# A change to a kernel

A Trainium2 kernel in Tile. Each change is traced through the code before it is run; then its result is given, and at the end why.

## The inputs

From the reference program:

~~~python
D_MODEL = 2048
BATCH = 1
SEQ = 512
DEPTH = 1
HEAD_DIM = 128
N_HEADS_A = 8
N_HEADS_B = 8
D_A = N_HEADS_A * HEAD_DIM
D_B = N_HEADS_B * HEAD_DIM
D_MIX = D_A + D_B
Q_RANK = 512
IDX_HEADS = 16
IDX_DIM = 64
TOPK_MAX = 256
N_BUCKETS = 32
MAX_DISTANCE = 128
Q_BLOCK = 128
N_GROUPS = 4
EXPERTS_PER_GROUP = 8
N_EXPERTS = N_GROUPS * EXPERTS_PER_GROUP
EXPERT_TOPK = 2
D_EXPERT = 512
MOE_BLOCK = 128
N_MOD = 6
EPS = 1e-6
IN_COLS = (Q_RANK, HEAD_DIM, HEAD_DIM, IDX_DIM, IDX_HEADS, D_B, D_B, D_B)
D_IN = sum(IN_COLS)
kernel_name = "hymba_dsa_stickbreak_hmoe_layer"
_drawn_inputs = setup_inputs
def setup_inputs(seed: int = 0) -> dict:
    key = jax.random.key(seed)
    ks = jax.random.split(key, 24)
    f = jnp.float32
    nrm = lambda k, shape, s: jax.random.normal(k, shape, f) * s
    L, D = DEPTH, D_MODEL
    return {
        "x": nrm(ks[0], (BATCH, SEQ, D), 1.0),
        "c": nrm(ks[1], (BATCH, D), 1.0),
        "w_mod": nrm(ks[2], (L, D, N_MOD * D), 0.5 * D ** -0.5),
        "b_mod": nrm(ks[3], (L, N_MOD * D), 0.02),
        "ln1_g": 1.0 + nrm(ks[4], (L, D), 0.02),
        "w_in": nrm(ks[5], (L, D, D_IN), D ** -0.5),
        "q_norm_g": 1.0 + nrm(ks[6], (L, Q_RANK), 0.02),
        "w_q_up": nrm(ks[7], (L, Q_RANK, D_A + IDX_HEADS * IDX_DIM), Q_RANK ** -0.5),
        "q_gain": 1.0 + nrm(ks[8], (L, HEAD_DIM), 0.02),
        "k_gain": 1.0 + nrm(ks[9], (L, HEAD_DIM), 0.02),
        "rel_bias": nrm(ks[10], (N_BUCKETS, N_HEADS_A), 0.5),
        "gn_a": 1.0 + nrm(ks[11], (L, D_A), 0.02),
        "gn_b": 1.0 + nrm(ks[12], (L, D_B), 0.02),
        "w_out": nrm(ks[13], (L, D_MIX, D), D_MIX ** -0.5),
        "ln2_g": 1.0 + nrm(ks[14], (L, D), 0.02),
        "router_g": nrm(ks[15], (L, D, N_GROUPS), D ** -0.5),
        "router_e": nrm(ks[16], (L, D, N_EXPERTS), D ** -0.5),
        "w_gate": nrm(ks[17], (L, N_EXPERTS, D, D_EXPERT), D ** -0.5),
        "w_up": nrm(ks[18], (L, N_EXPERTS, D, D_EXPERT), D ** -0.5),
        "w_down": nrm(ks[19], (L, N_EXPERTS, D_EXPERT, D), D_EXPERT ** -0.5),
    }
def setup_inputs(seed=0):
    import zlib
    import numpy as np
    out = dict(_drawn_inputs(seed))
    spreads = {}
    factors = {'ln1_g': 4.006,
     'q_norm_g': 4.74,
     'q_gain': 8.0,
     'k_gain': 8.0,
     'gn_a': 8.0,
     'gn_b': 7.873,
     'ln2_g': 4.507}
    for name, (base, spread) in spreads.items():
        noise = np.random.default_rng([zlib.crc32(name.encode()), seed]).standard_normal(out[name].shape)
        drawn = base * np.exp(spread * noise) if base else spread * noise
        out[name] = __import__('jax').numpy.asarray(drawn.astype(out[name].dtype))
    for name, factor in factors.items():
        out[name] = (out[name] * factor).astype(out[name].dtype)
    return out
~~~

## The kernel

This version passes the check below. Parts that the changes do not touch are left out, as marked.

~~~python
import math
from contextlib import ExitStack
import numpy as np
import concourse.bass as bass
import concourse.tile as tile
from concourse import mybir
from concourse.bass import ds
from concourse._compat import with_exitstack
F32 = mybir.dt.float32
F32R = mybir.dt.float32r
BF = mybir.dt.bfloat16
I32 = mybir.dt.int32
AF = mybir.ActivationFunctionType
OP = mybir.AluOpType
AX = mybir.AxisListType
PSUM = bass.MemoryType.PSUM
P = 128
S = 512
D = 2048
HD = 128
NA = 848
NE = 32
EPS = 1e-6
NEG = -1e30
SEL = -3e38
CAP = 64
V_SC1, V_SH1, V_SC2, V_SH2, V_LN1, V_LN2, V_C = (16 * i for i in range(7))
V_QN, V_QG, V_KG, V_GA, V_GB = 112, 116, 117, 118, 126
NV = 134
C_ID, C_US, C_CM, C_SK, C_EI, C_D8, C_D4, C_K, C_T = 0, 128, 256, 384, 400, 432, 440, 444, 508
NC_ = 516
AWAY = 4096
ORDER = ("B0", "B4", "Q2", "Q3", "Q0", "Q1", "B1", "B3", "B5")
SEGS = ("B0 B4 Q2 Q3", "Q0 Q1 B1", "B3", "B5", "O0 O1", "O2 O3 O4 O5")
MODS = (5, 7, 4, 11, 4, 30)
RATES = (1.2, 1.4, 1.1, 1.5, 0.6, 0.95, 0.2, 0.8, 0.65)
ROOM = (3, 3, 4)
PRE = 3
FAR = ("B0",)
SHARE = 6
CUT = (1280, 1280, 1536, 768)
class Lanes:
    def __init__(self, n):
        self.q, self.owed, self.k = [[] for _ in range(n)], 0.0, 0
    def add(self, lane, *gs):
        self.q[lane] += gs
    def tick(self, n=1.0):
        self.owed += n * len(self.q)
        while self.owed >= 1:
            self.owed -= 1
            q = self.q[self.k]
            self.k = (self.k + 1) % len(self.q)
            if q and next(q[0], StopIteration) is StopIteration:
                q.pop(0)
    def until(self, cond):
        while not cond():
            self.tick()
    def drain(self):
        self.until(lambda: not any(self.q))
@with_exitstack
def tile_hybrid_layer(ctx: ExitStack, tc, A, out, dbg=None):
# ... lines 62 to 65 left out
    sm = ctx.enter_context(tc.tile_pool(name="sm", bufs=1))
    big = ctx.enter_context(tc.tile_pool(name="big", bufs=23))
    ps = ctx.enter_context(tc.tile_pool(name="ps", bufs=4, space=PSUM))
    ctx.enter_context(tc.manual_schedule())
    def slot(shape, dt=F32, name="b"):
        t = big.tile(shape, dt, name=name, tag="b")
        return t
    def bank(tag, name, dt=F32):
        t = ps.tile([P, 512], dt, name=name, tag=tag)
        return t
    V, G, T, SC, Q = nc.vector, nc.gpsimd, nc.tensor, nc.scalar, nc.sync
    def act(o, i, f=AF.Copy, **kw):
        return SC.activation(o, i, f, **kw)
    def mm(o, l, r, start, stop, skip=False):
        return T.matmul(o, l, r, start=start, stop=stop, skip_group_check=skip)
    def debug(name, ap):
        if dbg is not None and name in dbg:
            G.dma_start(dbg[name], ap)
    def k2(shape, name, dt=F32):
        t = sm.tile(shape, dt, name=name, tag="k2", bufs=4)
        return t
    vecs = sm.tile([P, NV], F32, name="vecs")
    cst = sm.tile([P, NC_], F32, name="cst")
    ohd = k2([32, 384], "ohd")
    relb = sm.tile([32, 8], F32, name="relb")
    Q.dma_start(vecs, A["vecs"])
    xt = []
    def load_x(c):
        t = slot([P, 4, S], name=f"xt{c}")
        for e in range(2):
            Q.dma_start(t[:, 2 * e:2 * e + 2], xT.rearrange("(c e p j) t -> c e p j t", c=4, e=2, j=2)[c, e])
        xt.append(t)
# ... lines 98 to 101 left out
    one1 = sm.tile([P, 1], F32, name="one1")
    V.memset(one1, 1.0)
    mone1 = sm.tile([P, 1], F32, name="mone1")
    V.memset(mone1, -1.0)
    ones, mones = (t.to_broadcast([P, P]) for t in (one1, mone1))
    eps = sm.tile([P, 1], F32, name="eps")
    V.memset(eps, EPS)
    negU = sm.tile([P, P], F32, name="negU")
    cmask = cst[:, C_CM:C_CM + 128]
    ustrict = cst[:, C_US:C_US + 128]
    identb = sm.tile([P, P], BF, name="identb")
    smaskb = sm.tile([P, P], BF, name="smaskb")
    nc.scalar.preload_act_table_set("natural_log_exp_and_others")
    sil = sm.tile([P, 16], F32, name="sil")
# ... lines 116 to 119 left out
    def rstd(o, i, n):
        act(o, i, AF.Ln, scale=1.0 / n, bias=eps)
        act(o, o, AF.Exp, scale=-0.5)
        t = sm.tile(list(o.shape), F32, name="rt", tag="tmp", bufs=3)
        V.scalar_tensor_tensor(t, i, n * EPS, o, op0=OP.add, op1=OP.mult)
        V.scalar_tensor_tensor(t, t, 1.0 / n, o, op0=OP.mult, op1=OP.mult)
        V.tensor_scalar(t, t, -0.5, 1.5, op0=OP.mult, op1=OP.add)
        V.tensor_tensor(o, o, t, op=OP.mult)
# ... lines 128 to 136 left out
    CUTS = {SC2: CUT[0], SH2: CUT[1], G1: CUT[2], G2: CUT[3]}
    BCOL = 848
# ... lines 139 to 164 left out
    PIECES = tuple((256 * d, 256, 8) for d in range(8))
    items = []
    def halves(w):
        return [w] if w[0] == "A" else [w + (0,), w + (1,)]
# ... lines 169 to 177 left out
    def spread(ws, n):
        ws = [p for w in ws for p in halves(w)]
        for k, w in enumerate(ws):
            items.append(w)
            for _ in range(n * (k + 1) // len(ws) - n * k // len(ws)):
                items.append(later.pop(0))
    work = {n: [("B", int(n[1]), c) for c in range(4)] if n[0] == "B" else [("Q", int(n[1]))] for n in ORDER}
    OSEG = ((0, 0, 2), (1, 0, 2), (0, 2, 4), (1, 2, 4), (2, 0, 4), (3, 0, 4))
    work.update({f"O{k}": [("O", c, q) for q in range(a, b)] for k, (c, a, b) in enumerate(OSEG)})
    seg = [sum((work[n] for n in names.split()), []) for names in SEGS]
    for ws, n in zip(seg, MODS):
        spread(ws, n)
    n_phase1 = len(items)
    for n in range(NE // 2):
        items += [(k, 2 * n + r, c) for k in "gud" for c in range(4) for r in range(2)]
    raw, begun, n_loaded = {}, set(), 0
    def load_to(n):
        nonlocal n_loaded
        while n_loaded < min(n, len(items)):
            it = items[n_loaded]
            n_loaded += 1
            if it[0] in "BQO":
                it = it[:-1]
                if it in begun:
                    continue
                begun.add(it)
            ap, shape = src(it)
            t = slot(shape, name="w_" + "_".join(map(str, it)))
            if it[0] == "B":
                for e in range(2):
                    Q.dma_start(t[:, e], ap[:, e])
            else:
                Q.dma_start(t, ap)
            raw[it] = t
    deferred = []
    def later_run():
        for d in deferred:
            d[0] -= 1
        while deferred and deferred[0][0] <= 0:
            deferred.pop(0)[1]()
    modc = sm.tile([P, 64], F32, name="modc")
    a1, sh1, a2, sh2 = (modc[:, 16 * i:16 * i + 16] for i in range(4))
    accs, rowv = {}, {}
    def gemv(acc, w, s, cut, first):
        lo, hi = slice(0, cut), slice(cut, acc.shape[-1])
        if first:
            V.tensor_scalar(acc[:, lo], w[:, lo], s, None, op0=OP.mult)
            act(acc[:, hi], w[:, hi], AF.Identity, scale=s)
        else:
            V.scalar_tensor_tensor(acc[:, lo], w[:, lo], s, acc[:, lo], op0=OP.mult, op1=OP.add)
            act(w[:, hi], w[:, hi], AF.Identity, scale=s)
            G.tensor_tensor(acc[:, hi], acc[:, hi], w[:, hi], op=OP.add)
# ... lines 230 to 253 left out
    def first_cols(c):
        o, n, _ = PIECES[c]
        return n // 256, slice(o // 128, (o + n) // 128)
    def turned(v, c):
        pb = accs.pop((v, c))
        e, k = first_cols(c)
        row = sm.tile([P, 256 * e], F32, name="row", tag="tmp", bufs=3)
# ... lines 261 to 272 left out
    def sh1_done(c):
        pb, acc = bank("at", f"sh1{c}"), accs.pop((SH1, c))
        e, k = first_cols(c)
        l = acc.rearrange("p (m q j) -> p m j q", m=e, j=2)
        for m in range(e):
            for j in range(2):
                for q in range(4):
                    qs = slice(32 * q, 32 * q + 32)
                    mm(pb[qs, 2 * m + j:2 * m + j + 1], l[:, m, j, qs], one1, True, True)
        V.tensor_tensor(sh1[:, k], pb[:, :2 * e], vecs[:, V_SH1 + k.start:V_SH1 + k.stop], op=OP.add)
# ... lines 283 to 301 left out
    def split(src_t, shape, name):
        h, l = slot(shape, F32R, name=name + "H"), slot(shape, F32R, name=name + "L")
        act(h, src_t)
        V.tensor_tensor(l, src_t, h.bitcast(F32), op=OP.subtract)
        return h, l
    def make_h(c, j):
        if j == 0:
            hH.append(slot([P, 4, S], F32R, name=f"h{c}H"))
            hL.append(slot([P, 4, S], F32R, name=f"h{c}L"))
        k = 4 * c + j
        t, h = xt[c][:, j], hH[c][:, j]
        act(t, t, AF.Identity, scale=a1[:, k:k + 1], bias=sh1[:, k:k + 1])
        act(h, t)
        V.tensor_tensor(hL[c][:, j], t, h.bitcast(F32), op=OP.subtract)
        if j == 3:
            debug(f"hH{c}", hH[c].bitcast(F32))
            debug(f"hL{c}", hL[c].bitcast(F32))
    HL, low_eng = {}, [V]
    def w_chunk(it):
        if it[0] == "A":
            HL[it] = split(raw.pop(it), [P, 2, NA], "wa")
            return
        h = it[-1]
        w = raw.pop(it[:-1]) if h else raw[it[:-1]]
        t = slot([P, 2, 2, 512], F32R, name="hl")
        s = w[:, h] if it[0] == "B" else w[:, 2 * h:2 * h + 2]
        act(t[:, 0], s)
        low_eng[0].tensor_tensor(t[:, 1], s, t[:, 0].bitcast(F32), op=OP.subtract)
        HL[it] = (t[:, 0], t[:, 1])
    AHEAD, LAG = 3, 2
    n_done = 0
    def advance(it, lag):
        nonlocal n_done
        target = it if isinstance(it, int) else items.index(it)
        while n_done <= target:
            load_to(n_done + 1 + AHEAD)
            cur = items[n_done]
            n_done += 1
            if cur[0] == "m":
                mod_chunk(*cur[1:], lag)
            else:
                w_chunk(cur)
        load_to(n_done + AHEAD)
    rb = sm.tile([P, S], F32, name="rb", tag="rb", bufs=2)
    pss = bank("at", "xss")
    for c in range(4):
        load_x(c)
    AHEAD = 6
    load_to(6)
    for c in range(4):
        sq = slot([P, 4, S], name=f"xsq{c}")
        act(sq, xt[c], AF.Square)
        sr = sm.tile([P, S], F32, name="sqr", tag="tmp", bufs=3)
# ... lines 355 to 357 left out
    def times_rb(c, js, eng):
        for j in js:
            eng.tensor_tensor(xt[c][:, j], xt[c][:, j], rb, op=OP.mult)
# ... lines 361 to 366 left out
    b31 = sm.tile([8, 1], F32, name="b31")
# ... lines 368 to 372 left out
    dram = ctx.enter_context(tc.tile_pool(name="dram", bufs=1, space=bass.MemoryType.DRAM))
    bd = dram.tile([8, 384], F32, name="bd")
# ... lines 375 to 395 left out
    def three(o, l, r, first, last):
        mm(o, l[0], r[0], first, False, True)
        mm(o, l[0], r[1], False, False, True)
        mm(o, l[1], r[0], False, last, True)
    def add_to(o, pb, first):
        if first:
            act(o, pb)
        else:
            V.tensor_tensor(o, o, pb, op=OP.add)
    def piece(d):
# ... lines 406 to 409 left out
        A, B = ({e: HL.pop(k + (e,)) for e in es} for k in (("A", c), ("B", 2, c)))
        first, last = d == 0, d == len(PIECES) - 1
        def w(W, j, cs):
            return [t[:, j % 2, cs] for t in W[j // 2]]
        def h(j, ts=slice(0, S)):
            return hH[c][:, j, ts], hL[c][:, j, ts]
# ... lines 416 to 469 left out
    def first_main():
        for it in early:
            advance(it, 0)
            yield
        yield from range(3 - PRE)
        for h in range(2):
            advance((ORDER[0][0], int(ORDER[0][1]), 0, h), 0)
            yield
# ... lines 478 to 488 left out
    AHEAD = 3
    ksq = sm.tile([P, S], F32, name="ksq", tag="tmp", bufs=3)
    act(ksq, kp, AF.Square)
    cqH, cqL = [], []
    def chain_a():
# ... lines 494 to 501 left out
        kd = sm.tile([P, 4, 2, 64], F32, name="kd", tag="tmp", bufs=3)
# ... lines 503 to 505 left out
        rc = sm.tile([P, S], F32, name="rc", tag="rb", bufs=2)
        rk = sm.tile([P, S], F32, name="rk", tag="rb", bufs=2)
# ... lines 508 to 519 left out
        kq = sm.tile([P, 1], F32, name="kq")
# ... lines 521 to 534 left out
    rq = sm.tile([P, 2, 4, 4], F32, name="rq")
# ... lines 536 to 588 left out
    def q_norm(n):
        pq = bank("at", "qss")
        for i in range(4):
            sq = sm.tile([P, S], F32, name="qsq", tag="tmp", bufs=3)
            act(sq, qa[n][:, i], AF.Square)
            yield
            for tt in range(4):
                mm(pq[:, 4 * i + tt:4 * i + tt + 1], sq[:, 128 * tt:128 * tt + 128], one1, True, True)
        rstd(rq[:, n], pq[:, :16].rearrange("p (i t) -> p i t", i=4), HD)
        yield
        rq_done[n] = True
# ... lines 600 to 602 left out
    def index(i):
        W = 128 * (i + 1)
# ... lines 605 to 607 left out
        for hh in range(16):
# ... lines 609 to 612 left out
            rt = sm.tile([P, S], F32, name="rt", tag="tmp", bufs=3)
# ... lines 614 to 618 left out
    def topk(i):
        while not indexed[i]:
            yield
        W = 128 * (i + 1)
        acc = sel[i]
        for r in range(16):
            m8 = sm.tile([P, 8], F32, name="m8", tag="m8", bufs=2)
# ... lines 626 to 631 left out
    def dsa(i, hp):
        W = 128 * (i + 1)
# ... lines 634 to 639 left out
        nm = sm.tile([P, 6], F32, name="nm", tag="nm", bufs=2)
# ... lines 641 to 718 left out
    def stick_pv(h, buf):
# ... lines 720 to 728 left out
        else:
            t = sm.tile([P, S], F32, name="sqt", tag="tmp", bufs=3)
# ... lines 731 to 736 left out
    def room():
        return ROOM[0] if len(todo) > 4 else ROOM[1] if dsa_left[0] else ROOM[2] if h_left[0] > 2 else 5
    def sticks(left=0):
        while stick_left[0] > left:
            if weighed and vb_done[weighed[0][0] // 4]:
                yield from stick_pv(*weighed.pop(0))
            elif len(todo) > left and opened[0] < room() and kb_done[todo[0] // 4] and qb_done[todo[0] // 4]:
                yield from stick(todo.pop(0))
            else:
                yield
    stick_left = [8]
    oS = {}
    def norm_o(n, o, gn):
        while (dsa_left, stick_left)[n][0]:
            yield
        if n == 0:
            ss = [k2([P, S], "ssa")]
            act(ss[0], o[0][:, 0], AF.Square)
            for h in range(1, 8):
                sq = sm.tile([P, S], F32, name="osq", tag="tmp", bufs=3)
                act(sq, o[h // 4][:, h % 4], AF.Square)
                G.tensor_tensor(ss[0], ss[0], sq, op=OP.add)
                yield
        else:
            ss = ssb[:1]
            V.tensor_tensor(ss[0], ssb[0], ssb[1], op=OP.add)
        yield
        pb = bank("at", f"on{n}")
        for g, sq in enumerate(ss):
            mm(pb, ones, sq, g == 0, g == len(ss) - 1)
        r = sm.tile([P, S], F32, name=f"ro{n}", tag="rb", bufs=2)
        yield
        rstd(r, pb, 1024)
        yield
        for g in range(2):
            while not h_left[0] <= 2:
                yield
            h, l = (slot([P, 4, S], F32R, name=f"o{n}{g}{z}") for z in "HL")
            for hh in range(5):
                if hh < 4:
                    k = gn + 4 * g + hh
                    V.scalar_tensor_tensor(o[g][:, hh], o[g][:, hh], vecs[:, k:k + 1], r, op0=OP.mult, op1=OP.mult)
                    act(h[:, hh], o[g][:, hh])
                if hh:
                    i = hh - 1
                    V.tensor_tensor(l[:, i], o[g][:, i], h[:, i].bitcast(F32), op=OP.subtract)
                    if i % 2:
                        yield
            oS[n, g] = h, l
            debug(f"o{n}{g}", o[g])
    h_left = [4]
    lanes = Lanes(4)
    main = []
    for n in ORDER:
        main += [(n[0], int(n[1])) + (c, h) if n[0] == "B" else (n[0], int(n[1]), h)
                 for c in range(4 if n[0] == "B" else 1) for h in range(2)]
    def steps(name, rate):
        for it in (it for it in main if it[0] + str(it[1]) == name):
            advance(it, LAG)
            nx = main.index(it) + (2 if name in FAR else 1)
            if nx < len(main):
                advance(main[nx], LAG)
            for _ in (main_b if it[0] == "B" else main_q)(*it[1:]):
                lanes.tick(rate)
            later_run()
    lanes.add(0, chain_a())
    lanes.add(1, make_tb())
    steps("B0", 0.5)
    lanes.drain()
    lanes.add(2, sticks(4))
    lanes.add(3, sticks(4))
    steps("B4", RATES[0])
    steps("Q2", RATES[0])
    steps("Q3", RATES[0])
    low_eng[0] = G
    lanes.add(0, index(1), index(2), index(3), sticks())
    lanes.add(1, topk(1), topk(2), topk(3), norm_o(0, qa, V_GA))
    steps("Q0", RATES[1])
    steps("Q1", RATES[1])
    lanes.add(2, *(dsa(i, hp) for i in range(4) for hp in (0, 2)), sticks())
    lanes.add(3, *(dsa(i, hp) for i in range(4) for hp in (1, 3)), sticks(), norm_o(1, qb, V_GB))
    steps("B1", RATES[2])
    steps("B3", RATES[3])
    low_eng[0] = V
    steps("B5", RATES[4])
    lanes.until(lambda: (0, 1) in oS)
    x_v = x.rearrange("(t p) d -> p t d", p=P)
    out_v = out.rearrange("(t p) d -> p t d", p=P)
    x1 = []
    ssx = sm.tile([P, 4, 4], F32, name="ssx")
    Rs = slot([P, 2, 16, 36], name="router")
    R0, R3 = Rs[:, 0], Rs[:, 1]
    G.dma_start(R0, A["router"].rearrange("p (j n) -> p j n", j=16))
    rowb = sm.tile([P, 36], F32, name="rowb")
    rt = [None]
    oneb = sm.tile([P, 1], BF, name="oneb")
    tokv = sm.tile([P, 4, 5], BF, name="tokv")
    def router_b():
        V.tensor_copy(identb, ustrict)
        V.tensor_copy(oneb, one1)
        V.tensor_copy(tokv[:, :, 0:2].rearrange("p t n -> p n t"),
                      cst[:, C_T:C_T + 8].rearrange("p (n t) -> p n t", n=2))
        pb = bank("at", "rowb")
        for j in range(16):
            mm(pb[:, :36], sh2[:, j:j + 1].to_broadcast([P, P]), R0[:, j], j == 0, j == 15)
        V.tensor_copy(rowb, pb[:, :36])
    def router_w():
        V.tensor_tensor(R3, R0, a2[:, :, None].to_broadcast([P, 16, 36]), op=OP.mult)
        rt[0] = bank("at", "router")
    def main_o(c, q, h, start, stop):
        wH, wL = HL.pop(("O", c, q, h))
        if start:
            mbanks["b"] = [bank("mm", f"O{c}{i}") for i in range(4)]
        if q == 0 and h == 0:
            xc = slot([P, 4, 512], name=f"x1_{c}")
            Q.dma_start(xc, x_v[:, :, 512 * c:512 * c + 512])
            x1.append(xc)
        pm = mbanks["b"]
        oH, oL = oS[q // 2, q % 2]
        for t in range(4):
            ts = slice(128 * t, 128 * t + 128)
            for jj in range(2):
                j = 2 * h + jj
                first, last = start and jj == 0, stop and jj == 1
                mm(pm[t], oH[:, j, ts], wH[:, jj], first, False)
                mm(pm[t], oH[:, j, ts], wL[:, jj], False, False)
                mm(pm[t], oL[:, j, ts], wH[:, jj], False, last)
            if (c, q, h) == (3, 3, 1):
                add_up(c, t, pm, V)
                keep(c, t)
                if t:
                    turn(c, t - 1)
                if t > 1:
                    route(c, t - 2)
            yield
        if stop:
            if c == 3:
                turn(c, 3)
                route(c, 2)
                route(c, 3)
                V.tensor_reduce(rs, ssx, axis=AX.X, op=OP.add)
                rstd(r2, rs, D)
            while len(deferred) > (2 if c == 3 else 0):
                later_run()
            if c < 3:
                for t in range(4):
                    add_up(c, t, pm, G)
                if q == 3:
                    keep(c)
                    lanes.add(0, resid(c))
    r2, rs = (sm.tile([P, 4], F32, name=n) for n in ("r2", "rs"))
    x1T = {}
    def add_up(c, t, pm, eng):
        tmp = sm.tile([P, S], F32, name="mix", tag="tmp", bufs=3)
        V.tensor_tensor(tmp, pm[t], rowv[G1][:, 512 * c:512 * c + 512], op=OP.mult)
        eng.tensor_tensor(x1[c][:, t], x1[c][:, t], tmp, op=OP.add)
    x1d = dram.tile([S, D], F32, name="x1d")
    def keep(c, t=None):
        ts = slice(0, 4) if t is None else slice(t, t + 1)
        G.dma_start(x1d.rearrange("(t p) d -> p t d", p=P)[:, ts, 512 * c:512 * c + 512], x1[c][:, ts])
    def turn(c, t):
        pt = bank("at", "x1t")
        for j in range(4):
            T.transpose(pt[:, 128 * j:128 * j + 128], x1[c][:, t].rearrange("p (k j) -> p j k", j=4)[:, j], ident)
        x1T[t] = sm.tile([P, S], F32, name="x1T", tag="rb", bufs=2)
        jk = sm.tile([P, S], F32, name="jk", tag="tmp", bufs=3)
        if (c, t) == (3, 3):
            act(jk, x1[c][:, t], AF.Square, accum_out=ssx[:, t, c:c + 1])
            act(x1T[t], pt)
        else:
            act(x1T[t], pt)
            act(jk, x1[c][:, t], AF.Square, accum_out=ssx[:, t, c:c + 1])
    def route(c, t):
        for j in range(4):
            mm(rt[0][:, 36 * t:36 * t + 36], x1T[t][:, 128 * j:128 * j + 128], R3[:, 4 * c + j],
               c == 0 and t == 0 and j == 0, c == 3 and t == 3 and j == 3, True)
    def resid(c):
        if c == 0:
            router_w()
        if c == 2:
            router_b()
        for t in range(5):
            if t < 4:
                turn(c, t)
            if t:
                route(c, t - 1)
            yield
        debug(f"x1_{c}", x1[c])
    seg_of = {("O", c, q, h): k for k, (c, a, b) in enumerate(OSEG) for q in range(a, b) for h in range(2)}
    main_os = list(seg_of)
    ends = {("O", c, b - 1, 1) for c, a, b in OSEG}
    starts = {("O", c, a, 0) for c, a, b in OSEG}
    for k, it in enumerate(main_os):
        if it == ("O", 0, 2, 0):
            lanes.until(lambda: (1, 1) in oS)
        if k == len(main_os) - 1:
            advance(n_phase1 - 1, 1)
            lanes.drain()
            xg = [slot([P, D], name="xg0")]
            G.memset(xg[0], 0.0)
        advance(main_os[min(k + 1, len(main_os) - 1)], LAG)
        for _ in main_o(*it[1:], it in starts, it in ends):
            lanes.tick(RATES[5 + min(seg_of[it], 3)])
        if k < len(main_os) - 1:
            later_run()
    lanes.drain()
    load_to(n_phase1 + 16)
    def st(shape, name):
        return sm.tile(shape, F32, name=name)
    lgt = k2([P, 4, 36], "lgt")
    V.tensor_tensor(lgt, rt[0][:, :144].rearrange("p (t e) -> p t e", t=4), r2[:, :, None].to_broadcast([P, 4, 36]),
                    op=OP.mult)
    V.tensor_tensor(lgt, lgt, rowb[:, None, :].to_broadcast([P, 4, 36]), op=OP.add)
    debug("lgt", lgt)
    gl, le = lgt[:, :, 0:4], lgt[:, :, 4:36].rearrange("p t (g e) -> p t g e", g=4)
    scratch, used = k2([P, 512], "scratch"), [0]
    def part(shape):
        n, o = math.prod(shape[1:]), used[0]
        used[0] += n
        v = scratch[:, o:o + n]
        return v if len(shape) == 2 else v.rearrange("p (a b) -> p a b", a=shape[1])
    def bc(v, n):
        return v[:, :, None].to_broadcast([P, 4, n])
    def exps(o, i, m, n, name):
        z = part([P, 4])
        V.tensor_tensor(o, i, bc(m, n), op=OP.subtract)
        act(o, o, AF.Exp)
        V.tensor_reduce(z, o, axis=AX.X, op=OP.add)
        V.reciprocal(z, z)
        return z
    def first_max(oh, m, i, order, n, name):
        V.reduce_max(out=m, in_=i, axis=AX.X)
        V.tensor_tensor(oh, i, bc(m, n), op=OP.is_equal)
        V.tensor_tensor(oh, oh, order[:, None, :].to_broadcast([P, 4, n]), op=OP.mult)
        w = part([P, 4])
        V.reduce_max(out=w, in_=oh, axis=AX.X)
        V.tensor_tensor(oh, oh, bc(w, n), op=OP.is_equal)
    slotk = cst[:, C_SK:C_SK + 16]
    pg, ohg, mg = part([P, 4, 4]), part([P, 4, 4]), part([P, 4])
    d4, d8 = cst[:, C_D4:C_D4 + 4], cst[:, C_D8:C_D8 + 8]
    first_max(ohg, mg, gl, d4, 4, "fmg")
    tmp = sm.tile([P, 4, 4, 8], F32, name="lsel", tag="tmp", bufs=3)
    V.tensor_tensor(tmp, le, ohg[:, :, :, None].to_broadcast([P, 4, 4, 8]), op=OP.mult)
    l8, p8 = part([P, 4, 8]), part([P, 4, 8])
    V.tensor_reduce(l8, tmp.rearrange("p t g e -> p t e g"), axis=AX.X, op=OP.add)
    oh1, oh2, m1, m2 = part([P, 4, 8]), part([P, 4, 8]), part([P, 4]), part([P, 4])
    first_max(oh1, m1, l8, d8, 8, "fm1")
    V.scalar_tensor_tensor(p8, oh1, NEG, l8, op0=OP.mult, op1=OP.add)
    first_max(oh2, m2, p8, d8, 8, "fm2")
    ohu = part([P, 4, 8])
    V.tensor_tensor(ohu, oh1, oh2, op=OP.add)
    M, Mu = k2([P, 2, 4, 32], "M"), sm.tile([P, 4, 32], BF, name="Mu")
    def spread_out(o, oh):
        V.tensor_tensor(o.rearrange("p t (g e) -> p t g e", g=4), ohg[:, :, :, None].to_broadcast([P, 4, 4, 8]),
                        oh[:, :, None, :].to_broadcast([P, 4, 4, 8]), op=OP.mult)
    spread_out(Mu, ohu)
    pp = bank("at", "pos")
    mm(pp[:, :128], identb, Mu.rearrange("p t e -> p (t e)"), True, False, True)
    for u in range(4):
        mm(pp[:, 32 * u + 32:160], oneb.to_broadcast([P, P]), Mu[:, u:u + 1].to_broadcast([P, 4 - u, 32]), False, u == 3,
           True)
    pos = pp[:, :128].rearrange("p (t e) -> p t e", t=4)
    ra, rb_ = part([P, 4]), part([P, 4])
    V.tensor_copy(tokv[:, :, 2], r2)
    V.tensor_tensor(ra, r2, tokv[:, :, 2], op=OP.subtract)
    V.tensor_copy(tokv[:, :, 3], ra)
    V.tensor_tensor(rb_, ra, tokv[:, :, 3], op=OP.subtract)
    V.tensor_copy(tokv[:, :, 4], rb_)
    pm0 = part([P, 4, 2])
    V.scalar_tensor_tensor(pm0, Mu[:, :, 0:2], float(-AWAY), pos[:, :, 0:2], op0=OP.mult, op1=OP.add)
    ohk = sm.tile([P, 4, 2, 64], BF, name="ohk", tag="tmp", bufs=3)
    V.tensor_tensor(ohk, cst[:, None, None, C_K:C_K + 64].to_broadcast([P, 4, 2, 64]),
                    pm0[:, :, :, None].to_broadcast([P, 4, 2, 64]), op=OP.is_equal)
    pf = bank("at", "first")
    for t in range(4):
        mm(pf[:, 0:5], ohk[:, t].rearrange("p e k -> p (e k)"), tokv[:, t], t == 0, t == 3)
    f5, g0 = st([P, 5], "f5"), sm.tile([P, 6], F32, name="gs", tag="gs", bufs=3)
    gi0 = sm.tile([P, 2], I32, name="gi0")
    V.tensor_copy(f5, pf[:, 0:5])
    for k in range(2):
        V.scalar_tensor_tensor(g0[:, k:k + 1], f5[:, 0:1], 2.0 * AWAY + k, f5[:, 1:2], op0=OP.add, op1=OP.add)
    V.tensor_copy(gi0, g0[:, 0:2])
    HALF = D // 2
    for k in range(2):
        G.indirect_dma_start(xg[0][:, HALF * k:HALF * k + HALF], None, x1d.rearrange("t (k n) -> (t k) n", k=2),
                             bass.IndirectOffsetOnAxis(ap=gi0[:, k:k + 1], axis=0), bounds_check=2 * S - 1,
                             oob_is_err=False)
    V.tensor_tensor(g0[:, 2:3], f5[:, 2:3], f5[:, 3:4], op=OP.add)
    V.tensor_tensor(g0[:, 2:3], g0[:, 2:3], f5[:, 4:5], op=OP.add)
    while deferred:
        later_run()
    for i, oh in enumerate((oh1, oh2)):
        spread_out(M[:, i], oh)
    posE = sm.tile([P, 4, 32], F32, name="posE", tag="tmp", bufs=3)
    V.tensor_tensor(posE, pos,
                    cst[:, None, C_EI:C_EI + 32].to_broadcast([P, 4, 32]), op=OP.add)
    key = st([P, 2, 4], "key")
    for i in range(2):
        kt = sm.tile([P, 4, 32], F32, name="kt", tag="tmp", bufs=3)
        V.tensor_tensor(kt, M[:, i], posE, op=OP.mult)
        V.tensor_reduce(key[:, i], kt, axis=AX.X, op=OP.add)
    cnt = st([P, 32], "cnt")
    V.tensor_copy(cnt, pp[:, 128:160])
    def make_row(dst, col):
        pb = bank("at", "rows")
        for t in range(4):
            mm(pb[:, 128 * t:128 * t + 128], col[:, t:t + 1].to_broadcast([P, P]), ident, True, True)
        act(dst, pb)
    zg, gt = exps(pg, gl, mg, 4, "zg"), st([P, 2, 4], "gt")
    z8, p2 = exps(p8, l8, m1, 8, "z8"), part([P, 4])
    V.tensor_tensor(p8, p8, oh2, op=OP.mult)
    V.tensor_reduce(p2, p8, axis=AX.X, op=OP.add)
    V.tensor_tensor(p2, p2, z8, op=OP.mult)
    den = part([P, 4])
    V.tensor_tensor(den, z8, p2, op=OP.add)
    V.reciprocal(den, den)
    V.tensor_tensor(den, den, zg, op=OP.mult)
    V.tensor_tensor(gt[:, 0], z8, den, op=OP.mult)
    V.tensor_tensor(gt[:, 1], p2, den, op=OP.mult)
    debug("key", key)
    debug("gt", gt)
    def match(sk):
        oT = k2([P, S], "oT", F32R)
        t1 = sm.tile([P, S], F32, name="t1", tag="tmp", bufs=3)
        V.tensor_scalar(t1, rows[:, 0], sk, None, op0=OP.is_equal)
        V.scalar_tensor_tensor(oT, rows[:, 1], sk, t1, op0=OP.is_equal, op1=OP.add)
        return oT
    def find(sk, xs):
        oT = match(sk)
        g = sm.tile([P, 6], F32, name="gs", tag="gs", bufs=3)
        gi = sm.tile([P, 1], I32, name="gi", tag="gi", bufs=3)
        t2 = sm.tile([P, S], F32, name="t2", tag="tmp", bufs=3)
        V.scalar_tensor_tensor(t2, oT.bitcast(F32), 1.0, toki, op0=OP.mult, op1=OP.mult, accum_out=g[:, 0:1])
        V.tensor_scalar(g[:, 1:2], g[:, 0:1], float(AWAY), None, op0=OP.add)
        V.tensor_copy(gi, g[:, 1:2])
        G.indirect_dma_start(xs, None, x1d[:, :], bass.IndirectOffsetOnAxis(ap=gi[:, 0:1], axis=0),
                             bounds_check=S - 1, oob_is_err=False)
        t3 = sm.tile([P, S], F32, name="t3", tag="tmp", bufs=3)
        V.scalar_tensor_tensor(t3, oT.bitcast(F32), 1.0, rrow, op0=OP.mult, op1=OP.mult, accum_out=g[:, 2:3])
        return oT, g
    def gates(sk, g):
        for i in range(2):
            t2 = sm.tile([P, S], F32, name="t2", tag="tmp", bufs=3)
            V.scalar_tensor_tensor(t2, rows[:, i], sk, rows[:, 2 + i], op0=OP.is_equal, op1=OP.mult,
                                   accum_out=g[:, 3 + i:4 + i])
        V.tensor_tensor(g[:, 5:6], g[:, 3:4], g[:, 4:5], op=OP.add)
        return g[:, 5:6]
    def normed(xs, g, cs=slice(0, D)):
        V.tensor_scalar(xs[:, cs], xs[:, cs], g[:, 2:3], None, op0=OP.mult)
    def turn_x(xe, xs, c, dve=0):
        pb = bank("at", "ga")
        for j in range(4):
            T.transpose(pb[:, 128 * j:128 * j + 128],
                        xs[:, 512 * c:512 * c + 512].rearrange("p (k j) -> p j k", j=4)[:, j], ident)
        for j in range(4):
            k = 4 * c + j
            if j >= 4 - dve:
                V.tensor_scalar(xe[:, k], pb[:, 128 * j:128 * j + 128], a2[:, k:k + 1], sh2[:, k:k + 1],
                                op0=OP.mult, op1=OP.add)
            else:
                act(xe[:, k], pb[:, 128 * j:128 * j + 128], AF.Identity, bias=sh2[:, k:k + 1], scale=a2[:, k:k + 1])
    acc = x1
    def gated(y, g, yH, yL, q):
        cs = slice(512 * q, 512 * q + 512)
        yt = sm.tile([P, S], F32, name="yt", tag="tmp", bufs=3)
        V.scalar_tensor_tensor(yt, y, g, rowv[G2][:, cs], op0=OP.mult, op1=OP.mult)
        act(yH[:, cs], yt)
        V.tensor_tensor(yL[:, cs], yt, yH[:, cs].bitcast(F32), op=OP.subtract)
    def combine(oT, yH, yL, q, t, tag="at"):
        pb = bank(tag, "cb")
        cs = slice(512 * q, 512 * q + 512)
        ts = slice(128 * t, 128 * t + 128)
        mm(pb, oT[:, ts], yH[:, cs], True, False)
        mm(pb, oT[:, ts], yL[:, cs], False, True)
        return lambda: V.tensor_tensor(acc[q][:, t], pb, acc[q][:, t], op=OP.add)
    def add_pair(oT, yH, yL):
        for q in range(4):
            for f in [combine(oT, yH, yL, q, t, "mm") for t in range(4)]:
                f()
            yield
    def last_pair(oT, yH, yL):
        for q in range(4):
            for t in range(4):
                combine(oT, yH, yL, q, t)()
                if t % 2:
                    Q.dma_start(out_v[:, t - 1:t + 1, 512 * q:512 * q + 512], acc[q][:, t - 1:t + 1])
                yield
    AH = 12
    base = n_phase1
    def need(i, k, e, c):
        load_to(base + i + 1 + AH)
        return raw.pop((k, e, c))
    def flat(g):
        for _ in g:
            pass
    def gate_fn(pb):
        sg = sm.tile([P, S], F32, name="sg", tag="rb", bufs=2)
        act(sg, pb, AF.Silu)
        return sg
    def hidden(sg, pb):
        u = sm.tile([P, S], F32, name="u", tag="rb", bufs=2)
        V.tensor_tensor(u, sg, pb, op=OP.mult)
        return u
    def hidden_t(u):
        pt = bank("at", "uT")
        for f in range(4):
            T.transpose(pt[:, 128 * f:128 * f + 128], u[:, 128 * f:128 * f + 128], ident)
        uT = k2([P, S], "uT")
        act(uT, pt)
        return uT
    def down(py, uT, f, ws):
        for r in range(2):
            hs = slice(64 * r, 64 * r + 64)
            mm(py[hs], uT[:, 128 * f + 64 * r:128 * f + 64 * r + 64], ws[r], f == 0, f == 3, True)
    xe = slot([P, 16, P], name="xe")
    g = g0
    for c in range(4):
        normed(xg[0], g, slice(512 * c, 512 * c + 512))
        turn_x(xe, xg[0], c, 2)
    token_rows = []
    def make_rows():
        rows, more = slot([P, 4, S], name="rows"), slot([P, 2, S], name="more")
        G.dma_start(more[:, 1], A["toki"])
        make_row(rows[:, 0], key[:, 0])
        make_row(rows[:, 1], key[:, 1])
        make_row(more[:, 0], r2)
        make_row(rows[:, 2], gt[:, 0])
        make_row(rows[:, 3], gt[:, 1])
        xg.append(slot([P, D], name="xg1"))
        G.memset(xg[1], 0.0)
        return rows, more[:, 0], more[:, 1]
    done = iter(())
    NP = NE // 2
    for n in range(NP):
        pgu = []
        i = 24 * n
        last = n == NP - 1
        for k in "gu":
            po = bank("at", k)
            pgu.append(po)
            for c in range(4):
                if (k, c) == ("g", 0 if n else 2):
                    if n == 0:
                        rows, rrow, toki = make_rows()
                        oT = match(slotk[:, 0:1])
                    gate = gates(slotk[:, n:n + 1], g)
                    if not last:
                        after = find(slotk[:, n + 1:n + 2], xg[(n + 1) % 2])
                ws = [need(i + r, k, 2 * n + r, c) for r in range(2)]
                i += 2
                for j in range(4):
                    for r in range(2):
                        hs = slice(64 * r, 64 * r + 64)
                        mm(po[hs], xe[:, 4 * c + j, hs], ws[r][:, j], c == 0 and j == 0, c == 3 and j == 3, True)
                if (k, c) in (("g", 2), ("u", 1)):
                    next(done, None)
            if k == "g":
                sg = gate_fn(po)
        u = hidden(sg, pgu[1])
        next(done, None)
        uT = hidden_t(u)
        next(done, None)
        flat(done)
        if not last:
            normed(xg[(n + 1) % 2], after[1])
            xe = slot([P, 16, P], name="xe")
        py = [bank("mm", f"y{q}") for q in range(4)]
        if last:
            yH, yL = slot([P, D], F32R, name="yH"), slot([P, D], F32R, name="yL")
            done = last_pair(oT, yH, yL)
        for f in range(4):
            ws = [need(i + r, "d", 2 * n + r, f) for r in range(2)]
            i += 2
            if last:
                for k in range(4):
                    down(py[f], uT, k, [w[:, k] for w in ws])
                gated(py[f], gate, yH, yL, f)
                for _ in range(4 if f else 0):
                    next(done)
                continue
            for q in range(4):
                down(py[q], uT, f, [w[:, 512 * q:512 * q + 512] for w in ws])
                if q % 2 and f < 2:
                    turn_x(xe, xg[(n + 1) % 2], 2 * f + q // 2)
        if last:
            break
        yH, yL = slot([P, D], F32R, name="yH"), slot([P, D], F32R, name="yL")
        for q in range(4):
            gated(py[q], gate, yH, yL, q)
        done = add_pair(oT, yH, yL)
        oT, g = after
    flat(done)
    nbk = st([P, 32], "nbk")
    V.tensor_scalar(nbk, cnt, float(CAP), None, op0=OP.is_gt)
    for b in range(1, 4):
        V.scalar_tensor_tensor(nbk, cnt, float(CAP + 128 * b), nbk, op0=OP.is_gt, op1=OP.add)
    tot = st([P, 1], "tot")
    toti = sm.tile([P, 1], I32, name="toti")
    V.tensor_reduce(tot, nbk, axis=AX.X, op=OP.add)
    V.tensor_copy(toti, tot)
    reg = nc.values_load(toti[0:1, 0:1], min_val=0, max_val=16,
                         skip_runtime_bounds_check_because="1024 assignments fill under 16 such blocks")
    with tc.If(reg > 0):
        ov = k2([P, 512], "ov")
        end = ov[:, 0:64].rearrange("p (i e) -> p i e", i=2)
        j32, ohe, pc = ov[:, 64:96], ov[:, 96:128], ov[:, 256:257]
        V.tensor_scalar(pc, slotk[:, 0:1], 512.0, -448.0, op0=OP.is_ge, op1=OP.mult)
        V.tensor_tensor(pc, pc, slotk[:, 0:1], op=OP.add)
        V.tensor_copy(end[:, 0], nbk)
        for i in range(5):
            k, a, b = 1 << i, end[:, i % 2], end[:, (i + 1) % 2]
            V.tensor_copy(b[:, :k], a[:, :k])
            V.tensor_tensor(b[:, k:], a[:, k:], a[:, :32 - k], op=OP.add)
        end = end[:, 1]
        num = ov[:, 257:258]
        V.memset(num, 0.0)
        with tc.For_i(0, reg, 1):
            oc = ov[:, 264:272]
            ei = sm.tile([P, 1], I32, name="ei")
            V.tensor_scalar(j32, end, num, None, op0=OP.is_le)
            V.tensor_reduce(oc[:, 0:1], j32, axis=AX.X, op=OP.add)
            V.tensor_copy(ei, oc[:, 0:1])
            V.tensor_scalar(oc[:, 1:2], oc[:, 0:1], 512.0, None, op0=OP.mult)
            V.tensor_scalar(ohe, cst[:, C_EI:C_EI + 32], oc[:, 1:2], None, op0=OP.is_equal)
            V.tensor_tensor(j32, end, nbk, op=OP.subtract)
            V.tensor_tensor(j32, j32, ohe, op=OP.mult)
            V.tensor_reduce(oc[:, 2:3], j32, axis=AX.X, op=OP.add)
            V.tensor_tensor(oc[:, 3:4], num, oc[:, 2:3], op=OP.subtract)
            V.tensor_scalar(oc[:, 3:4], oc[:, 3:4], 128.0, float(CAP), op0=OP.mult, op1=OP.add)
            V.tensor_tensor(oc[:, 3:4], oc[:, 3:4], oc[:, 1:2], op=OP.add)
            V.tensor_tensor(oc[:, 4:5], oc[:, 3:4], pc, op=OP.add)
            er = nc.values_load(ei[0:1, 0:1], engines=[mybir.EngineType.SP], min_val=0, max_val=NE - 1,
                                skip_runtime_bounds_check_because="a count of experts that end before a block")
            oT, g = find(oc[:, 4:5], xg[0])
            g = (g, gates(oc[:, 4:5], g))
            normed(xg[0], g[0])
            xo = slot([P, 16, P], name="xo")
            for c in range(4):
                turn_x(xo, xg[0], c)
            pgu = [bank("at", f"go{i}") for i in range(2)]
            for pk, wv in zip(pgu, (w_g_v, w_u_v)):
                for c in range(4):
                    w = slot([P, 4, 512], name="wo")
                    Q.dma_start(w, wv[ds(er, 1), c].rearrange("a p j f -> p (a j) f"))
                    for j in range(4):
                        mm(pk, xo[:, 4 * c + j], w[:, j], c == 0 and j == 0, c == 3 and j == 3)
            uT = hidden_t(hidden(gate_fn(pgu[0]), pgu[1]))
            py = [bank("mm", f"yo{i}") for i in range(4)]
            for f in range(4):
                w = slot([P, D], name="wo")
                Q.dma_start(w, w_d_v[ds(er, 1), f].rearrange("a p d -> p (a d)"))
                for q in range(4):
                    mm(py[q], uT[:, 128 * f:128 * f + 128], w[:, 512 * q:512 * q + 512], f == 0, f == 3)
            yH, yL = slot([P, D], F32R, name="yH"), slot([P, D], F32R, name="yL")
            for q in range(4):
                gated(py[q], g[1], yH, yL, q)
            for q in range(4):
                for t in range(4):
                    combine(oT, yH, yL, q, t)()
            V.tensor_scalar(num, num, 1.0, None, op0=OP.add)
        for q in range(4):
            Q.dma_start(out_v[:, :, 512 * q:512 * q + 512], acc[q])
_CST = None
def _constants():
    p = np.arange(128)
    cst = np.zeros((128, NC_), np.float32)
    cst[:, C_ID:C_ID + 128] = np.eye(128)
    cst[:, C_CM:C_CM + 128] = np.where(p[None, :] > p[:, None], NEG, 0.0)
    cst[:, C_US:C_US + 128] = (p[:, None] < p[None, :])
    key = (p // 64) * 512 + p % 64
    cst[:, C_SK:C_SK + 16] = key[:, None] + 1024 * np.arange(16)[None, :]
    cst[:, C_EI:C_EI + 32] = 512 * np.arange(32)[None, :]
    cst[:, C_D8:C_D8 + 8] = np.arange(8, 0, -1)[None, :]
    cst[:, C_D4:C_D4 + 4] = np.arange(4, 0, -1)[None, :]
    cst[:, C_K:C_K + 64] = np.arange(64)[None, :] - AWAY
    cst[:, C_T:C_T + 4] = 2 * p[:, None]
    cst[:, C_T + 4:C_T + 8] = 256 * np.arange(4)[None, :] - 2 * AWAY
    flip = (p[:, None] + p[None, :] == 127).astype(np.float32)
    d = 255 - np.arange(384)
    dd = np.maximum(d, 1).astype(np.float32)
    large = 16 + (np.log(dd / np.float32(16)) / np.float32(math.log(8)) * 16).astype(np.int32)
    b = np.where(d < 16, d, np.minimum(large, 31))
    ohd = ((b[None, :] == np.arange(32)[:, None]) & (d >= 0)[None, :]).astype(np.float32)
    return cst, ohd, flip
def _prepare(inputs):
    f = lambda n: np.asarray(inputs[n])
    fold = lambda v: v.reshape(4, 128, 4, -1).transpose(1, 0, 2, 3).reshape(128, -1)
    fold8 = lambda v: v.reshape(8, 128, 2).transpose(1, 0, 2).reshape(128, -1)
# ... lines 1325 to 1331 left out
    a = {
# ... lines 1333 to 1336 left out
        "toki": np.tile(np.arange(512, dtype=np.float32) - AWAY, (128, 1)),
    }
    return {k: np.ascontiguousarray(v) for k, v in a.items()}
def kernel(**inputs):
    import concourse.bacc as bacc
    from concourse.bass_utils import run_bass_kernel_spmd
    arrays = _prepare(inputs)
    nc = bacc.Bacc("TRN2", target_bir_lowering=False, num_devices=1)
    aps = {n: nc.dram_tensor(f"in_{n}", a.shape, mybir.dt.from_np(a.dtype), kind="ExternalInput").ap()
           for n, a in arrays.items()}
    o = nc.dram_tensor("out_0_dram", (512, 2048), F32, kind="ExternalOutput").ap()
    with tile.TileContext(nc) as tc:
        tile_hybrid_layer(tc, aps, o)
    r = run_bass_kernel_spmd(nc, [{f"in_{n}": a for n, a in arrays.items()}], core_ids=[0])
    return r.results[0]["out_0_dram"].reshape(1, 512, 2048)
~~~

## The check

Each version is built for the chip and then run in the instruction-level simulator with its race detector on. The run must end, and the outputs must be finite and agree with the reference within bounds. A version can fail by a data race, a semaphore race, a deadlock, NaN or inf, wrong values, a read of memory that it has not written, or a refusal by the build. The simulator fills memory that was never written with NaN and refuses most reads of bytes that still belong to an earlier tile. Tile gives a tile its slot at its first write; tiles of one tag take their slots in the order in which the code first writes them, while other ready work may be reordered; a deadlock over slots is found when the kernel is built.

## Change 1, to the kernel above

~~~diff
--- before.py
+++ after.py
@@ -940,7 +940,7 @@
         if k < len(main_os) - 1:
             later_run()
     lanes.drain()
-    load_to(n_phase1 + 16)
+    load_to(n_phase1 + 15)
     def st(shape, name):
         return sm.tile(shape, F32, name=name)
     lgt = k2([P, 4, 36], "lgt")
@@ -1121,7 +1121,7 @@
                 if t % 2:
                     Q.dma_start(out_v[:, t - 1:t + 1, 512 * q:512 * q + 512], acc[q][:, t - 1:t + 1])
                 yield
-    AH = 12
+    AH = 14
     base = n_phase1
     def need(i, k, e, c):
         load_to(base + i + 1 + AH)
~~~

### Trace

1. Hunks.
 - `load_to(n_phase1 + 16)` becomes `+ 15`: one weight load fewer before routing (tag "b", 23 slots of 8 KiB).
 - `AH = 12` becomes `14`: `load_to(base + i + 1 + AH)` in `need` runs two items further ahead (tag "b", the Q queue, key lookups in `raw`). No shape, PSUM tile or operand changes.

2. Is an item ever missing from `raw`, or loaded twice? At i=0, `load_to(base+15)` finds 15 items loaded and does nothing; i=1 loads item 15; i=2 and 3 load 16 and 17. `n_loaded` only grows and `min(n, len(items))` caps the end. In the last pair loads stop at 384. Each item is loaded before `raw.pop`, so this closes.

3. Long-lived "b" tiles during the expert loop: `x1` 4, `rows`, `more`, `xg0`, `xg1`, which is 8. `rowv[G2]` is read in `gated`; its allocation is in a left-out part. Taking it as a slot gives 9.
 In the old code, the start of pair n+1 holds 9 + xe + yH + yL = 12, and item 12 of the pair is loaded while earlier ones are unread. That is over 23, so the loads already wait for matmuls that the code writes later. Exceeding 23 in text order is therefore no proof of a cycle; each waiting first write must be followed to its release.

4. n=0, before the loop. `x1` 4, G2, `Rs`, `xg0` = 7, plus 15 weights = 22; xe makes 23, even with `Rs` unreleased. Fits.
 g, c=0 and c=1 load up to item 17. Items 16 and 17 wait at most for c=0 matmuls on items 0 and 1, which read only xe. After c=1: x1 4, G2, xg0, xe = 7, plus items 4..17 = 14, giving 21. `more` and `rows` make 23.
 Does `xg1`, first written by `G.memset(xg[1], 0.0)`, lock up? It needs a release from items 4 and 5. Their c=2 matmuls follow `make_row` on PE, which needs `key`, `r2`, `gt` and "at" banks. `act(dst, pb)` empties those banks into `rows` and `more`, which have slots. Nothing there reads xg1. Loads 18 and 19 come after xg1 in first-write order. The c=2 matmuls free two slots and the memset runs.

5. Middle pair, relative to 24n, d phase. At f=0, `need(16)` and `need(17)` ask for loads up to item 31. Nine long-lived tiles leave 14 weights: 16..29. Loads 30 and 31 take the slots of 16 and 17 after the four f=0 `down` calls. xe(n+1) is next in order and needs item 18 or 19, read at f=1.
 Can PE reach the end of f=1 without xe? Between the `down` calls stand transposes for c=0, c=1 and c=2, which write "at" banks and read xg. Tag "at" has 4 banks; g, u and uT were emptied by `gate_fn`, `hidden` and `act(uT, pt)` before d could start. Three banks fill without any evacuation, then `down(py[3], ...)` of f=1 completes before the c=3 transposes. Items 18 and 19 are released, xe gets a slot, the banks empty. Loads 32 and 33 follow xe in order and so cannot take its place.

6. End of d: `need(23)` asks up to item 37, 14 weights of the next pair. 9 + xe + items 24..36 = 23, so load 37 waits, then yH and yL.
 Releases: next pair's g, c=0 (items 24, 25) frees two for load 37 and yH; c=1 frees one for yL. Those matmuls need xe, already written, their loaded weights, and an "at" bank emptied by the earlier `turn_x`. The blocked `act(yH[:, cs], yt)` sits after all xe writes on ScalarE; `gates` and `find` held behind VectorE's yL write feed none of these matmuls. The first PE read of yH is `next(done, None)` at `(k, c) == ("g", 2)`, after c=0, 1 and 2. Three frees are needed and six come first. No cycle.

7. Rest of g and u: 12 tiles leave 11 weight slots. Loads come in consumption order, so the next pair of items is always resident; combine needs only yH, yL, oT and "mm" banks, which `gated` released. `flat(done)` precedes d on PE, so yH and yL are free again there.
 If an unseen slot made the long-lived count 10, load 31 and xe would take items 18 and 19, and 36, 37, yH, yL would take the four from c=0 and c=1: still before the combine.

8. Last pair: no loads remain, so 9 + 8 d weights + yH + yL fit. The overflow block starts after the loop with its own tiles unchanged. Values and ordering of accumulations do not change; the loads differ only in when they are issued, and Tile orders each reuse of a slot against its readers.

9. Weighing: the riskiest new waits are xe's first write in d, which now needs f=1, and yH/yL, which need g c=0 and c=1 of the next pair. The line that closes the latter is `if (k, c) in (("g", 2), ("u", 1)):`, as it puts the first reader behind enough releases. What remains is the left-out slot holders. The forecast is that this version passes.

Verdict before the run: it passes the check (chance of passing: 82 in 100).

### Result

The version passed the check.

## Why change 1 passed

A near version deadlocked:

~~~text
DeadlockException: Deadlock detected!
Tile rows_6591 (needed by I-6592, InstMatmult from kernel.py::80) is waiting for a slot of tag 'at' of pool 'ps' (bufs=4); all of that tag's slots are held by g_6547, rows_6573, rows_6579, rows_6585.
Tile rows_6570 (needed by I-6578, InstActivation from kernel.py::78) is waiting for a slot of tag 'b' of pool 'big' (bufs=23); all of that tag's slots are held by accv5_5692, more_6571, w_d_0_0_6548, w_d_0_1_6560, w_d_1_0_6558, w_g_0_2_6385, w_g_0_3_6389, w_g_1_2_6387, w_g_1_3_6391, w_u_0_0_6393, w_u_0_1_6397, w_u_0_2_6401, w_u_0_3_6405, w_u_1_0_6395, w_u_1_1_6399, w_u_1_2_6403, w_u_1_3_6407, x1_0_4794, x1_1_5006, x1_2_5543, x1_3_5963, xe_6506, xg0_6275.
[cut]
~~~

From that version to this one:

~~~diff
--- before.py
+++ after.py
@@ -941,5 +941,5 @@
             later_run()
     lanes.drain()
-    load_to(n_phase1 + 16)
+    load_to(n_phase1 + 15)
     def st(shape, name):
         return sm.tile(shape, F32, name=name)
@@ -1122,5 +1122,5 @@
                     Q.dma_start(out_v[:, t - 1:t + 1, 512 * q:512 * q + 512], acc[q][:, t - 1:t + 1])
                 yield
-    AH = 15
+    AH = 14
     base = n_phase1
     def need(i, k, e, c):
~~~

The place with no slack is `make_rows()` at `("g", 0 if n else 2)` in the first pair. By then `need` has run for i = 0 to 3, and items 0 to 3 are released by their matmuls. With `AH = 14` the last call is `load_to(base + 18)`, so items 4 to 17 remain: 14 weights. With `x1` 4, `accv5` (likely `rowv[G2]`), `xg0` and `xe` that is 21; `more` and `rows` fill the 23 slots exactly. `act(dst, pb)` can then empty the "at" banks, PE reaches the c=2 matmuls, and items 4 and 5 free slots for `xg1`.

With `AH = 15` the same call reaches item 18, `w_d_0_1`. The message lists 15 weights, the same 7 tiles and `more`: 23, so `rows_6570` waits. Three undrained `rows` banks and `g_6547` hold all four "at" banks, so the fourth `make_row` matmul `I-6592` waits, and the c=2 matmuls that would release weights stand behind it on PE.

The deciding line is `AH = 14`. The rule, that a first write waits for a slot of its tag, comes from the message. The other line, `load_to(n_phase1 + 15)`, does not alter this count, since the loads reach item 17 by i=3 either way.

On a chip. No chip run of this version is shown, and a pass in the simulator leaves that open.

The trace in hindsight. Step 4 decided it: its "giving 21. `more` and `rows` make 23" recounts correctly and is the exact margin the near version exceeded by one.

Step 9 is false in its ranking: "The riskiest new waits are xe's first write in d". The tightest is `rows` in `make_rows`, at 23 of 23; by count, `AH = 15` would still leave xe item 19's slot and yH/yL four of six frees (not run).

The counts in steps 2, 3 and 5 to 8 recount correctly. Step 3 took the slot for `rowv[G2]` as an assumption; the near message lists `accv5_5692` among the holders, likely that tile. The pass settles the doubt left over unseen slot holders.

To carry over. When a prefetch depth grows in a pool shared with other tiles, count the slots held at each first write whose release lies behind it in PE order, here `rows` in the first pair, and check that the loads at the new depth do not take that tile's slot.
